# A change to a kernel

A Trainium2 kernel in raw Bass. Each change is traced through the code before it is run; then its result is given, and at the end why.

## The inputs

From the reference program:

~~~python
D_MODEL = 1024
BATCH = 1
SEQ = 1024
DEPTH = 1
HEAD_DIM = 64
POOL_WINDOWS = (2, 4, 8, 16)
POOL_GROUP = 64
POOL_WIDTH = POOL_GROUP * len(POOL_WINDOWS)
ATTN_CONFIGS = ((128, 1), (512, 4), (2048, 16))
HEADS_PER_GROUP = 4
N_ATTN_HEADS = HEADS_PER_GROUP * len(ATTN_CONFIGS)
ATTN_WIDTH = N_ATTN_HEADS * HEAD_DIM
MIX_WIDTH = POOL_WIDTH + ATTN_WIDTH
IN_PROJ_WIDTH = POOL_WIDTH + 3 * ATTN_WIDTH
ATTN_BLOCK = 64
PEER_HEADS = 8
PEER_N_KEYS = 128
PEER_N_EXPERTS = PEER_N_KEYS * PEER_N_KEYS
PEER_HALF = 128
PEER_QUERY_DIM = 2 * PEER_HALF
PEER_TOPK = 16
PEER_CHUNK = 128
RMS_EPS = 1e-6
NEG_INF = -1e30
kernel_name = "hybrid_pool_dilated_alibi_peer_block"
_drawn_inputs = setup_inputs
def setup_inputs(seed: int = 0) -> dict:
    key = jax.random.key(seed)
    ks = jax.random.split(key, 12)
    f32 = jnp.float32
    x = jax.random.normal(ks[0], (BATCH, SEQ, D_MODEL), f32)
    g_mix = 1.0 + 0.02 * jax.random.normal(ks[1], (DEPTH, D_MODEL), f32)
    w_in = jax.random.normal(ks[2], (DEPTH, D_MODEL, IN_PROJ_WIDTH), f32) * D_MODEL ** -0.5
    w_pool = jax.random.normal(ks[3], (DEPTH, len(POOL_WINDOWS), POOL_GROUP, POOL_GROUP), f32) * POOL_GROUP ** -0.5
    pool_scale = 1.0 + 0.02 * jax.random.normal(ks[4], (DEPTH, POOL_WIDTH), f32)
    w_out = jax.random.normal(ks[5], (DEPTH, MIX_WIDTH, D_MODEL), f32) * MIX_WIDTH ** -0.5
    g_ffn = 1.0 + 0.02 * jax.random.normal(ks[6], (DEPTH, D_MODEL), f32)
    w_peer_q = jax.random.normal(ks[7], (DEPTH, D_MODEL, PEER_HEADS * PEER_QUERY_DIM), f32) * D_MODEL ** -0.5
    peer_subkeys = jax.random.normal(ks[8], (DEPTH, PEER_HEADS, 2, PEER_N_KEYS, PEER_HALF), f32) * PEER_HALF ** -0.5
    peer_u = jax.random.normal(ks[9], (DEPTH, PEER_N_EXPERTS, D_MODEL), f32) * D_MODEL ** -0.5
    peer_v = jax.random.normal(ks[10], (DEPTH, PEER_N_EXPERTS, D_MODEL), f32) * PEER_HEADS ** -0.5
    g_final = 1.0 + 0.02 * jax.random.normal(ks[11], (D_MODEL,), f32)
    return {"x": x, "g_mix": g_mix, "w_in": w_in, "w_pool": w_pool, "pool_scale": pool_scale,
            "w_out": w_out, "g_ffn": g_ffn, "w_peer_q": w_peer_q, "peer_subkeys": peer_subkeys,
            "peer_u": peer_u, "peer_v": peer_v, "g_final": g_final}
def setup_inputs(seed=0):
    import zlib
    import numpy as np
    out = dict(_drawn_inputs(seed))
    spreads = {}
    factors = {'g_mix': 3.025, 'pool_scale': 9.841, 'g_final': 7.991, 'g_ffn': 8.0}
    for name, (base, spread) in spreads.items():
        noise = np.random.default_rng([zlib.crc32(name.encode()), seed]).standard_normal(out[name].shape)
        drawn = base * np.exp(spread * noise) if base else spread * noise
        out[name] = __import__('jax').numpy.asarray(drawn.astype(out[name].dtype))
    for name, factor in factors.items():
        out[name] = (out[name] * factor).astype(out[name].dtype)
    return out
~~~

## The kernel

This version passes the check below. Parts that the changes do not touch are left out, as marked.

~~~python
import concourse.bass as bass
from concourse import mybir
from contextlib import ExitStack
F32 = mybir.dt.float32
F32R = mybir.dt.float32r
U32 = mybir.dt.uint32
ALU = mybir.AluOpType
ACT = mybir.ActivationFunctionType
AX = mybir.AxisListType
P = 128
D = 1024
S = 1024
KC = D // P
NT = S // P
HALF = 512
DH = 64
GROUPS = 3
DIL = (1, 4, 16)
NRES = DIL
SPAN = 64
# ... lines 21 to 23 left out
NK = 128
FAR = 3.0e38
IN_PIECES = 2 + 6 * GROUPS
OUT_PIECES = KC
Q_PIECES = 2 * PH
W_OUT0 = IN_PIECES
# ... lines 30 to 34 left out
HT = (4, DT - 4)
# ... lines 36 to 38 left out
GR = 4
# ... lines 40 to 42 left out
A2_BODIES = U_STEPS - STRIPS
B0 = A_BODIES + A2_BODIES
C0 = B0 + STRIPS
V_STEPS1 = BODIES - C0
# ... lines 47 to 52 stand in the diff
        return [(r * SPAN, SPAN) for r in range(NRES[2])]
    length = S // NRES[g]
    out = []
    for r in range(NRES[g]):
        for x in range(length // P + 1):
            lo, hi = max(x * P - SPAN, 0), min(x * P + SPAN, length)
            out.append((r * length + lo, hi - lo))
    return out
def window(g, b):
    if g == 2:
        return b * P, 0, P, [(b, P)]
    per = S // NRES[g] // P
    r, x = b // per, b % per
    lo = SPAN if x == 0 else 0
    hi = 2 * P - SPAN if x == per - 1 else 2 * P
    return b * P - SPAN + lo, lo, hi - lo, [(r * (per + 1) + x, P - lo), (r * (per + 1) + x + 1, hi - P)]
def by_residue(ap, g, r0, nr, l0, nl):
    n = NRES[g]
    return ap.rearrange("p (l r) -> p r l", r=n)[:, r0:r0 + nr, l0:l0 + nl]
def build(nc, x, g_mix, w_in, w_pool, pool_scale, w_out, g_ffn, w_q, subkeys, u, u_rows, v, g_final,
          ident_c, iota_c, bias01_c, bias2_c, sel_c, edge_c, inv_c, out):
    ctx = ExitStack()
    with ctx:
        base = (nc.sbuf_base + 63) // 64 * 64
        def at(name, kb, shape, dt=F32):
            return nc.alloc_sbuf_tensor_at(name, shape, dt, offset=base + int(kb * 1024))
        def sem(name):
            return ctx.enter_context(nc.semaphore(name))
        h_hi = at("h_hi", 0, [P, KC, S], F32R)
        h_lo = at("h_lo", 32, [P, KC, S], F32R)
        xs = at("xs", 64, [P, NT, D])
        ot = at("ot", 64, [P, 2 * GROUPS, S])
        pmix = at("pmix", 88, [P, 2, S])
        w_raw = at("w_raw", 96, [P, 2, 1024])
        w_hi = at("w_hi", 104, [P, 2, 1024], F32R)
        w_lo = at("w_lo", 112, [P, 2, 1024], F32R)
# ... lines 89 to 100 stand in the diff
        inv = at("inv", 127.8125, [P, 2])
        xn = at("xn", 128, [P, 2, D])
        bias01 = at("bias01", 128, [P, 8, 2 * P])
        bias2 = at("bias2", 136, [P, 4, P])
        qt = [at(f"qt{s}", 138 + 28 * s, [P, 2, S]) for s in range(2)]
        kt = [at(f"kt{s}", 146 + 28 * s, [P, 2, S]) for s in range(2)]
        vt = [at(f"vt{s}", 154 + 28 * s, [P, 12, 4 * DH]) for s in range(2)]
        sc = at("sc", 194, [P, 2, 2, 2 * P])
        pr = at("pr", 198, [P, 2, 2, 2 * P])
        pt = at("pt", 202, [P, 2, 4, P])
        PADW = S + 16
# ... lines 112 to 122 stand in the diff
        ix1 = at("ix1", 162, [P, NT, PH, 2, TOP], U32)
        ix1f = at("ix1f", 170, [P, NT, PH, 2, TOP])
        cand = at("cand", 178, [P, PH, TOP * TOP])
        eq = at("eq", 186, [P, PH, TOP, TOP])
# ... lines 127 to 137 left out
        rows = at("rows", 182, [P, GR, D])
# ... lines 139 to 147 left out
        v_hi = at("v_hi", 64, [P, VJ, D], F32R)
        v_lo = at("v_lo", 80, [P, VJ, D], F32R)
        a_hi = at("a_hi", 96, [P, VJ, HALF], F32R)
        a_lo = at("a_lo", 104, [P, VJ, HALF], F32R)
        prod = at("prod", 112, [P, 2, HALF])
        zero = at("zero", 116, [P, HALF], F32R)
        y = at("y", 138, [P, NT, D])
        yo = at("yo", 170, [P, 2, D])
        bank = [ctx.enter_context(nc.psum_tensor(f"bank{k}", [P, HALF], F32)) for k in range(8)]
        act_d = nc.dram_tensor("act_d", [NK, P, DS], F32).ap()
        g_d = nc.dram_tensor("g_d", [STRIPS, P, NK, TW], F32).ap()
# ... lines 159 to 164 stand in the diff
        raw_in = [sem("raw_in0"), sem("raw_in1")]
        hi_done = sem("hi_done")
        lo_done = sem("lo_done")
# ... lines 168 to 174 left out
        pj_done = sem("pj_done")
        pj_free = sem("pj_free")
# ... lines 177 to 179 left out
        pool_ev = sem("pool_ev")
        qk_done = sem("qk_done")
        s_done = sem("s_done")
# ... lines 183 to 185 left out
        pv_done = sem("pv_done")
        ot_ev = sem("ot_ev")
        st_done = sem("st_done")
        st_ev = sem("st_ev")
        al_st = sem("al_st")
        al_e = sem("al_e")
        bc_done = sem("bc_done")
        bc_mul = sem("bc_mul")
        mx_hi = sem("mx_hi")
        mx_lo = sem("mx_lo")
# ... lines 196 to 242 left out
        def bcast_row(row):
            return bass.AP(tensor=row.tensor, offset=row.offset, ap=[[0, P]] + [list(a) for a in row.ap[-1:]])
        PIECE_BANKS = [2, 4]
        for g in range(GROUPS):
            for _ in range(4):
                PIECE_BANKS.append(PIECE_BANKS[-1] + 2)
            PIECE_BANKS += [PIECE_BANKS[-1] + len(v_tiles(g))] * 2
        PJ_G = [PIECE_BANKS[2 + 6 * g + 5] for g in range(GROUPS)]
        PJ_IN = PIECE_BANKS[-1]
# ... lines 252 to 257 stand in the diff
            sp.dma_start(gain[:, :], bcast_row(g_mix)).then_inc(gain_in, 16)
# ... lines 259 to 265 stand in the diff
                        sp.dma_start(dst, src).then_inc(cst_in, 16)
            def load_piece(n, src):
                if n >= 2:
                    sp.wait_ge(lo_done, n - 1)
                sp.dma_start(w_raw[:, n % 2, :], src).then_inc(raw_in[n % 2], 16)
            for n in range(IN_PIECES):
                load_piece(n, win_d[n])
                if n == 2:
                    sp.wait_ge(xt_done, LO_BANKS)
                    sp.dma_start(bias01[:, :, :], bias01_c).then_inc(bias_in, 16)
                    sp.dma_start(bias2[:, :, :], bias2_c).then_inc(bias_in, 16)
# ... lines 277 to 282 stand in the diff
                if i < 2:
                    load_piece(W_Q0 + i, wq_d[i])
            for i in range(NT):
# ... lines 286 to 318 left out
            def loads(hf, it, s):
                sp.dma_start(v_raw[:, s, :, :], v[bass.ds(it * (2 * VJ) + VJ * s, VJ), :, :]
                             .rearrange("j p d -> p j d")).then_inc(v_in[s], 16)
                t0, n = hf * HALF, HT[hf] * P
# ... lines 323 to 348 left out
        def _(pool):
            def lower(n, dst, hi):
                pool.wait_ge(hi_done, n + 1)
                nc.gpsimd.tensor_tensor(dst, w_raw[:, n % 2, :], hi, ALU.subtract).then_inc(lo_done, 1)
# ... lines 353 to 359 stand in the diff
                pool.wait_ge(hi_done, it * 2 + (W_U0 + s + 1))
                nc.gpsimd.tensor_tensor(w_lo[:, s, :], w_raw[:, s, :], w_hi[:, s, :],
                                        ALU.subtract).then_inc(lo_done, 1)
# ... lines 363 to 390 left out
            for hf in range(2):
                with pool.Fori(0, NG2) as it:
                    for s in range(2):
                        for j in range(VJ):
# ... lines 395 to 398 left out
                            nc.gpsimd.tensor_tensor(v_lo[:, j, :], v_raw[:, s, j, :], v_hi[:, j, :],
                                                    ALU.subtract).then_inc(vl_done, 1)
# ... lines 401 to 403 left out
        def _(act):
            def upper(n, dst):
                act.wait_ge(raw_in[n % 2], 16 * (n // 2 + 1))
                nc.scalar.activation(dst, w_raw[:, n % 2, :], ACT.Copy).then_inc(hi_done, 1)
            def upper_slot(n, m):
                if m >= 2:
                    act.wait_ge(pj_done, PIECE_BANKS[m - 2])
                upper(n, w_hi[:, n % 2, :])
            def norm_stats(k, i):
# ... lines 413 to 415 left out
                nc.scalar.activation(xn[:, i % 2, :], xs[:, i, :], ACT.Square,
                                     accum_out=ss[:, k, i:i + 1]).then_inc(ss_done, 1)
                act.wait_ge(rs_done, 2 * n + 1)
                nc.scalar.activation(std[:, k, i:i + 1], rstd[:, k, i:i + 1], ACT.Sqrt).then_inc(std_done, 1)
            def norm_upper(k, i):
                for c in range(2):
                    n = k * LO_BANKS + 2 * i + c
                    act.wait_ge(xt_done, n + 1)
                    nc.scalar.activation(h_hi[:, 4 * c:4 * c + 4, i * P:(i + 1) * P],
                                         bank[(4 if k else 0) + (2 * i + c) % 4][:, :]
                                         .rearrange("p (k t) -> p k t", k=4), ACT.Copy).then_inc(hh_done, 1)
# ... lines 427 to 435 left out
            def take(dst, src_of, scale=1.0):
                n = pj[0]
                act.wait_ge(pj_done, n + 1)
                nc.scalar.activation(dst, src_of(bank[n % 4]), ACT.Copy, scale=scale).then_inc(pj_free, 1)
# ... lines 440 to 445 left out
            def exps(g, k):
                n = g * UNITS + k
                c, b = k // NT, k % NT
                _, lo, w, _ = window(g, b)
                for e in range(2):
                    if e == 0:
                        act.wait_ge(s_done, 2 * n + 2)
# ... lines 453 to 458 left out
            def projections(g):
# ... lines 460 to 462 left out
                if g == 2:
                    act.wait_ge(pv_done, UNITS)
                for q in range(4):
                    n = 2 + 6 * g + q
                    dst = (qt if q < 2 else kt)[g % 2][:, q % 2, :].rearrange("p (r l) -> p r l", r=n_res)
# ... lines 468 to 473 left out
                for j, (_, rows) in enumerate(v_tiles(g)):
                    dst = vt[0][SPAN * (j % 2):SPAN * (j % 2) + rows, j // 2, :] if g == 2 else vt[g][0:rows, j, :]
                    take(dst, lambda b: b[0:rows, 0:4 * DH])
# ... lines 477 to 481 left out
            for _ in projections(0):
                pass
            for g in range(1, GROUPS):
# ... lines 485 to 512 stand in the diff
                act.wait_ge(x1_done, 2 * i + 2)
                norm_stats(1, i)
                if i:
# ... lines 516 to 528 left out
            def chunk(it, s, first, ahead):
# ... lines 530 to 535 left out
                if ahead:
                    act.wait_ge(raw_in[s], it * 16 + 16 * (W_U0 // 2 + 2))
                    nc.scalar.activation(w_hi[:, s, :], w_raw[:, s, :], ACT.Copy).then_inc(hi_done, 1)
# ... lines 539 to 548 left out
            def strip(it, s2, first):
                if not first:
                    act.wait_ge(g_out[s2], it * 16)
                for s in range(2):
                    for q in range(4):
                        n = 4 * s + q
                        act.wait_ge(gp_done, it * 16 + (8 * s2 + n + 1))
                        nc.scalar.activation(g_st[:, s2, :, 4 * n:4 * n + 4],
                                             bank[4 + n % 2][:, :].rearrange("p (t j) -> p j t", t=4),
                                             ACT.Copy).then_inc(gs_done, 1)
# ... lines 559 to 573 left out
            def upper_v(hf, it, s, j, first):
# ... lines 575 to 579 left out
                nc.scalar.activation(v_hi[:, j, :], v_raw[:, s, j, :], ACT.Copy).then_inc(vh_done, 1)
                act.wait_ge(pd_done, it * (2 * VJ) + (n + 1))
                n = HT[hf] * P
                nc.scalar.activation(a_hi[:, j, 0:n], prod[:, j % 2, 0:n], ACT.Copy).then_inc(ah_done, 1)
# ... lines 584 to 591 left out
            for i in range(NT):
# ... lines 593 to 598 left out
                nc.scalar.activation(yo[:, i % 2, :], y[:, i, :] if i < DT else ya[:, :], ACT.Square,
                                     accum_out=ss[:, 2, i:i + 1]).then_inc(ss_done, 1)
                act.wait_ge(rs_done, 2 * (2 * NT + i) + 1)
                nc.scalar.activation(std[:, 2, i:i + 1], rstd[:, 2, i:i + 1], ACT.Sqrt).then_inc(std_done, 1)
        @block.vector
        def _(dve):
            V = nc.vector
            def norm_scale(k, i, src, dst, done):
                n = k * NT + i
                dve.wait_ge(ss_done, n + 1)
                V.tensor_scalar(rstd[:, k, i:i + 1], ss[:, k, i:i + 1], 1.0 / D, EPS, ALU.mult,
                                ALU.add).then_inc(rs_done, 1)
                dve.wait_ge(std_done, n + 1)
                V.reciprocal(rstd[:, k, i:i + 1], std[:, k, i:i + 1]).then_inc(rs_done, 1)
                dve.wait_ge(rs_done, 2 * n + 2)
                V.scalar_tensor_tensor(out=dst, in0=src, scalar=rstd[:, k, i:i + 1], in1=gain[:, :],
                                       op0=ALU.mult, op1=ALU.mult).then_inc(done, 1)
            def norm_lower(k, i):
                for c in range(2):
                    n = k * LO_BANKS + 2 * i + c
                    dve.wait_ge(hh_done, n + 1)
                    cols = slice(i * P, (i + 1) * P)
                    V.tensor_tensor(h_lo[:, 4 * c:4 * c + 4, cols],
                                    bank[(4 if k else 0) + (2 * i + c) % 4][:, :].rearrange("p (k t) -> p k t", k=4),
                                    h_hi[:, 4 * c:4 * c + 4, cols], ALU.subtract).then_inc(hl_done, 1)
            dve.wait_ge(gain_in, 16)
            for i in range(NT):
                norm_scale(0, i, xs[:, i, :], xn[:, i % 2, :], xn_done)
                if i:
# ... lines 628 to 639 stand in the diff
                step(V.tensor_tensor(pb_[:, 0:n1], pp[:, c, 0:n1], pp[:, c, 1:n1 + 1], ALU.add))
                if c == 0:
                    step(V.tensor_tensor(pa[64:128, 0, 0:n2], pb_[64:128, 0:n2], pb_[64:128, 2:n2 + 2], ALU.add))
                    parts = ((0, 64, pb_[0:64, 7:7 + S]), (64, 128, pa[64:128, 0, 6:6 + S]))
                else:
                    step(V.tensor_tensor(pa[:, 1, 0:n2], pb_[:, 0:n2], pb_[:, 2:n2 + 2], ALU.add))
                    step(V.tensor_tensor(pb_[:, 0:n4], pa[:, 1, 0:n4], pa[:, 1, 4:n4 + 4], ALU.add))
                    step(V.tensor_tensor(pa[64:128, 1, 0:n8], pb_[64:128, 0:n8], pb_[64:128, 8:n8 + 8], ALU.add))
                    parts = ((0, 64, pb_[0:64, 4:4 + S]), (64, 128, pa[64:128, 1, 0:S]))
                for a, b, sums in parts:
                    dst = pmix[a:b, c, :]
# ... lines 651 to 654 left out
            for c in range(2):
                for hf in range(2):
                    n = 2 * c + hf
                    dve.wait_ge(pool_mm, n + 1)
                    V.tensor_scalar(pmix[:, c, hf * HALF:(hf + 1) * HALF], bank[6 + n % 2][:, :],
                                    pscale[:, c:c + 1], None, ALU.mult).then_inc(pool_ev, 1)
            def scores(g, k):
                n = g * UNITS + k
                c, b = k // NT, k % NT
                _, lo, w, _ = window(g, b)
                dve.wait_ge(qk_done, n + 1)
                if n >= 2:
# ... lines 667 to 673 stand in the diff
                n = g * UNITS + k
                dve.wait_ge(pt_done, n + 1)
                if n >= 2:
                    dve.wait_ge(pv_done, n - 1)
                tiles = window(g, k % NT)[3]
                for j, (_, rows) in enumerate(tiles):
                    src = bank[6][0:rows, :].rearrange("p (e j q) -> p e j q", e=2, j=2)[:, :, j, :]
                    dst = pt[0:rows, n % 2, :, :].rearrange("p (e j) q -> p e j q", e=2)[:, :, j, :]
                    ins = V.tensor_copy(dst, src)
                ins.then_inc(pt_ev, 1)
            def attn_out(g, k):
                n = g * UNITS + k
                c, b = k // NT, k % NT
                dve.wait_ge(pv_done, n + 1)
                per = S // NRES[g]
                if per >= P:
                    dst = by_residue(ot[:, 2 * g + c, :], g, b * P // per, 1, b * P % per, P)
# ... lines 691 to 745 stand in the diff
                V.tensor_tensor(h_lo[:, 2 + n // 2, cols], ot[:, n // 2, cols], h_hi[:, 2 + n // 2, cols],
                                ALU.subtract).then_inc(mx_lo, 1)
            dve.wait_ge(gain_in, 32)
            for i in range(NT):
                dve.wait_ge(x_in[i], 32)
                for hf in range(2):
                    n = 2 * i + hf
                    dve.wait_ge(op_done, n + 1)
                    cols = slice(hf * HALF, (hf + 1) * HALF)
                    V.tensor_tensor(xs[:, i, cols], bank[n % 4][:, :], xs[:, i, cols], ALU.add).then_inc(x1_done, 1)
# ... lines 756 to 765 left out
            for hp in range(Q_PIECES):
                h, half = hp // 2, hp % 2
                for q in range(2):
                    n = 2 * hp + q
                    dve.wait_ge(sc_done, n + 1)
                    src = [bank[4 + n % 4][:, t * NK:(t + 1) * NK] for t in range(4)]
# ... lines 772 to 780 left out
                    for t in range(4):
                        last = V.max_index(idx[t][:, 8:16], val[t][:, 8:16], rest[t])
                    group([last])
            for t in range(NT):
# ... lines 785 to 793 left out
                V.tensor_tensor(route[:, 2, t, :].rearrange("p (h k) -> p h k", h=PH), top2[:, :, :],
                                top2[:, :, 0:1].broadcast_to([P, PH, TOP]), ALU.subtract).then_inc(g_ask, 1)
# ... lines 796 to 815 left out
            V.tensor_tensor(gate, gate, gsum[:, 1, :, :].unsqueeze(3).broadcast_to([P, NT, PH, TOP]),
                            ALU.mult).then_inc(route_done, 1)
            def dots(it):
                for r in range(GR):
                    dve.wait_ge(row_in[r], it * 16 + 16)
                    V.tensor_tensor_reduce(rows[:, r, :], rows[:, r, :], xn[:, DT % 2, :], 1.0, 0.0, ALU.mult,
                                           ALU.add, uh4[:, r:r + 1]).then_inc(row_used, 1)
# ... lines 823 to 825 left out
            def add_rows(it):
                V.tensor_copy(w4[:, :], uh[:, bass.ds(it * GR, GR)]).then_inc(w4_cp, 1)
                dve.wait_ge(w4_cp, it + 1)
                for r in range(GR):
                    dve.wait_ge(row_in[r], it * 16 + 16 * (U_STEPS + 1))
                    V.scalar_tensor_tensor(out=ya[:, :], in0=rows[:, r, :], scalar=w4[:, r:r + 1], in1=ya[:, :],
                                           op0=ALU.mult, op1=ALU.add).then_inc(row_used, 1)
# ... lines 833 to 835 left out
            for n in range(6):
                w = HT[n % 2] * P
                dve.wait_ge(rt_done, n + 1)
                V.tensor_copy(route_t[:, n // 2, n % 2 * HALF:n % 2 * HALF + w], bank[4 + n % 4][:, 0:w]).then_inc(rt_ev, 1)
# ... lines 840 to 863 left out
            V.tensor_tensor(uh[:, :], uh[:, :], route[:, 2, DT, :], ALU.mult).then_inc(uh_gate, 1)
# ... lines 865 to 870 left out
            def gated(hf, it, s, j, first):
# ... lines 872 to 878 left out
                V.tensor_tensor(prod[:, j % 2, 0:w].rearrange("p (b t) -> p b t", t=TW),
                                a_raw[:, s, j, 0:w].rearrange("p (b t) -> p b t", t=TW),
                                g_raw[:, s, 0:w // TW, j * TW:(j + 1) * TW], ALU.mult).then_inc(pd_done, 1)
            def lower_a(hf, it, n, j):
                w = HT[hf] * P
                dve.wait_ge(ah_done, it * (2 * VJ) + (n + 1))
                V.tensor_tensor(a_lo[:, j, 0:w], prod[:, j % 2, 0:w], a_hi[:, j, 0:w],
                                ALU.subtract).then_inc(al_done, 1)
# ... lines 887 to 893 left out
            def add_residual(hf):
                for n in range(2 * HT[hf]):
                    i, c = 4 * hf + n // 2, n % 2
                    cols = slice(c * HALF, (c + 1) * HALF)
                    V.tensor_tensor(y[:, i, cols], y[:, i, cols], bank[n][:, :], ALU.add).then_inc(y_done, 1)
# ... lines 899 to 913 left out
        def _(pe):
            def both_halves(lhs_hi, lhs_lo, banks, done, n=HALF, between=None):
                for k in range(KC):
# ... lines 917 to 924 left out
                    if between is not None:
                        between(k)
            def norm_turn(k, i):
                n0 = k * NT + i
                pe.wait_ge(xn_done, n0 + 1)
                for c in range(2):
                    n = k * LO_BANKS + 2 * i + c
                    if 2 * i + c >= 4:
                        pe.wait_ge(hl_done, n - 3)
                    for q in range(4):
                        kc = 4 * c + q
# ... lines 936 to 942 stand in the diff
            pj = [0]
            def project(n):
                pe.wait_ge(lo_done, n + 1)
                b = pj[0]
                if b >= 4:
                    pe.wait_ge(pj_free, b - 2)
                both_halves(w_hi[:, n % 2, :], w_lo[:, n % 2, :], [bank[b % 4], bank[(b + 1) % 4]], pj_done)
                pj[0] = b + 2
            def project_v(g, j):
                n = 6 + 6 * g
                first, rows = v_tiles(g)[j]
                per = S // NRES[g]
                b = pj[0]
                pe.wait_ge(lo_done, n + 2)
                pe.wait_ge(pj_free, b - 3)
                for k in range(KC):
                    rhs = [w[:, k // 4, :].rearrange("p (k n) -> p k n", k=4)[:, k % 4, :] for w in (w_hi, w_lo)]
                    lhs = []
                    for h in (h_hi, h_lo):
                        lhs.append(by_residue(h[:, k, :], g, first // per, 1, first % per, rows)[:, 0, :])
                    dst = bank[b % 4][0:rows, 0:4 * DH]
                    pe.matmul(dst, lhs[0], rhs[0], start=(k == 0), stop=False)
                    pe.matmul(dst, lhs[0], rhs[1], start=False, stop=False)
                    ins = pe.matmul(dst, lhs[1], rhs[0], start=False, stop=(k == KC - 1))
                ins.then_inc(pj_done, 1)
                pj[0] = b + 1
            def projection_step(g, k):
                if k < 4:
                    project(2 + 6 * g + k)
                else:
                    for j in range(2 * (k - 4), min(2 * (k - 4) + 2, len(v_tiles(g)))):
                        project_v(g, j)
            def qk(g, k):
# ... lines 976 to 986 stand in the diff
                n = g * UNITS + k
                pe.wait_ge(p_done, n + 1)
                if n:
                    pe.wait_ge(pt_ev, n)
                _, lo, _, tiles = window(g, k % NT)
                for e in range(2):
                    for j, (_, rows) in enumerate(tiles):
                        c0 = lo if j == 0 else P
                        ins = pe.transpose(bank[6][0:rows, (2 * e + j) * P:(2 * e + j + 1) * P],
                                           pr[:, n % 2, e, c0:c0 + rows], ident[:, :])
                ins.then_inc(pt_done, 1)
            def pv(g, k):
                n = g * UNITS + k
                c = k // NT
                pe.wait_ge(pt_ev, n + 1)
                if n:
                    pe.wait_ge(ot_ev, n)
                tiles = window(g, k % NT)[3]
                for e in range(2):
                    for j, (tile, rows) in enumerate(tiles):
                        ins = pe.matmul(bank[7][DH * e:DH * e + DH, 0:P],
                                        vt[g % 2][0:rows, tile, (2 * c + e) * DH:(2 * c + e + 1) * DH],
                                        pt[0:rows, n % 2, 2 * e + j, :], start=(j == 0), stop=(j == len(tiles) - 1))
                ins.then_inc(pv_done, 1)
            project(0)
            project(1)
            for k in range(4 + (len(v_tiles(0)) + 1) // 2):
                projection_step(0, k)
            pool_steps = (8, 18)
            for c in range(2):
                pe.wait_ge(pool_st, pool_steps[c])
                for hf in range(2):
                    if c:
                        pe.wait_ge(pool_ev, hf + 1)
                    for a in (0, DH):
                        ins = pe.matmul(bank[6 + hf][a:a + DH, :], wpool[a:a + DH, c, :],
# ... lines 1023 to 1058 stand in the diff
                if i >= 2:
                    pe.wait_ge(x1_done, 2 * i - 2)
                toks = slice(i * P, (i + 1) * P)
                for k in range(KC):
# ... lines 1063 to 1073 stand in the diff
                if i:
                    norm_turn(1, i - 1)
            norm_turn(1, NT - 1)
            def key_scores(hp):
                pe.wait_ge(pj_free, PJ_IN + 2 * hp + 2)
                for q in range(2):
# ... lines 1080 to 1082 left out
                    for t in range(4):
                        ins = pe.matmul(bank[4 + n % 4][:, t * NK:(t + 1) * NK],
# ... lines 1085 to 1096 left out
            def chunk(it, s, first, between=None):
                pe.wait_ge(lo_done, it * 2 + (W_U0 + s + 1))
                if first:
                    pe.wait_ge(pj_free, PJ_ALL)
# ... lines 1101 to 1163 left out
def kernel(x, g_mix, w_in, w_pool, pool_scale, w_out, g_ffn, w_peer_q, peer_subkeys, peer_u, peer_v, g_final):
# ... lines 1165 to 1170 left out
    def cols(c0):
# ... lines 1172 to 1181 left out
    ins = {
# ... lines 1183 to 1191 left out
        "u": arr(np.asarray(peer_u)[0].reshape(NK, NK, KC, P).transpose(1, 3, 2, 0)).reshape(NK, P, 1024),
        "u_rows": arr(np.asarray(peer_u)[0].reshape(NK, NK, D).transpose(1, 0, 2)).reshape(NK * NK, D),
        "v": arr(np.asarray(peer_v)[0].reshape(NK, NK, D).transpose(1, 0, 2)),
        "g_final": arr(np.asarray(g_final).reshape(1, D)),
    }
    slopes = (2.0 ** (-8.0 * np.arange(1, 13) / 12)).astype(np.float32)
    q = np.arange(P)[:, None]
    rel = np.abs(np.arange(2 * P)[None, :] - SPAN - q)
    bias01 = np.stack([np.where(rel <= SPAN, slopes[h] * (DIL[h // 4] * rel).astype(np.float32), np.float32(1e30))
                       for h in range(8)], axis=1).astype(np.float32)
# ... lines 1202 to 1210 stand in the diff
    for g, w in enumerate((2, 4, 8, 16)):
        rows = slice(DH * (g % 2), DH * (g % 2) + DH)
        n = np.clip(t + w // 2, 0, S) - np.clip(t - w // 2, 0, S)
        edge[rows, g // 2, :] = (1.0 / n).astype(np.float32)
        inv[rows, g // 2] = 1.0 / w
    ins |= {"ident_c": np.eye(P, dtype=np.float32),
            "iota_c": np.ascontiguousarray(np.broadcast_to(np.arange(P, dtype=np.float32), (P, P))),
            "bias01_c": arr(bias01), "bias2_c": arr(bias2), "sel_c": sel, "edge_c": edge, "inv_c": inv}
    nc = bacc.Bacc("TRN2", target_bir_lowering=False, num_devices=1)
    aps = {n: nc.dram_tensor(f"in_{n}", a.shape, mybir.dt.from_np(a.dtype), kind="ExternalInput").ap()
# ... lines 1221 to 1225 left out
~~~

## The check

Each version is built for the chip and then run in the instruction-level simulator with its race detector on. The run must end, and the outputs must be finite and agree with the reference within bounds. A version can fail by a data race, a semaphore race, a deadlock, NaN or inf, wrong values, a read of memory that it has not written, or a refusal by the build. The simulator fills memory that was never written with NaN and refuses most reads of bytes that still belong to an earlier tile.

## Change 1, to the kernel above

~~~diff
--- before.py
+++ after.py
@@ -47,6 +47,8 @@
 NG2 = NK // 8
 assert U_STEPS - V_STEPS1 == NG2
 VJ = 4
+QT = S // 4
+WO_EARLY = 3
 UNITS = 16
 def v_tiles(g):
     if g == 2:
@@ -89,12 +91,12 @@
         gain = at("gain", 120, [P, D])
         ident = at("ident", 124, [P, P])
         iota = at("iota", 124.5, [P, P])
-        stat_nm = at("stat_nm", 125, [P, GROUPS, NT, 4])
-        stat_den = at("stat_den", 125.375, [P, GROUPS, NT, 4])
-        ss = at("ss", 125.75, [P, 3, NT])
-        std = at("std", 125.875, [P, 3, NT])
-        rstd = at("rstd", 126, [P, 3, NT])
-        sel = at("sel", 126.125, [4, 2, P])
+        stats = at("stats", 125, [P, 2, P])
+        stat_nm, stat_den = [stats[:, k, 0:GROUPS * NT * 4].rearrange("p (g b h) -> p g b h", g=GROUPS, b=NT)
+                             for k in range(2)]
+        ss = at("ss", 126, [P, 3, NT])
+        std = at("std", 126.125, [P, 3, NT])
+        rstd = at("rstd", 126.25, [P, 3, NT])
         wpool = at("wpool", 127.125, [P, 2, DH])
         pscale = at("pscale", 127.625, [P, 2])
         edge = at("edge", 127.6875, [P, 2, 16])
@@ -112,11 +114,10 @@
         pp = at("pp", 166, [P, 2, PADW])
         pa = at("pa", 174.125, [P, 2, PADW])
         pb_ = at("pb_", 182.25, [P, PADW])
-        lt = at("lt", 138, [4, 2, GROUPS, S])
-        mn = at("mn", 162, [4, S])
-        den = at("den", 166, [4, S])
-        wo_hi = at("wo_hi", 138, [P, KC, D], F32R)
-        wo_lo = at("wo_lo", 170, [P, KC, D], F32R)
+        lt = at("lt", 104, [P, 2, GROUPS, QT])
+        mn = at("mn", 110, [P, 2, QT])
+        sel = at("sel", 128, [P, 4, 2, P])
+        wo = [at(f"wo{k}", base, [P, 2, D], F32R) for k, base in enumerate((166, 174, 182, 142, 150, 158, 190, 198))]
         sk = at("sk", 138, [P, 2 * PH, NK])
         q2 = at("q2", 146, [P, 2, S])
         top1 = at("top1", 154, [P, NT, PH, 2, TOP])
@@ -159,6 +160,8 @@
         x1_d = nc.dram_tensor("x1_d", [NT, P, D], F32).ap()
         cst_in = sem("cst_in")
         bias_in = sem("bias_in")
+        sel_in = sem("sel_in")
+        stat_pad = sem("stat_pad")
         gain_in = sem("gain_in")
         x_in = [sem(f"x_in{i}") for i in range(NT)]
         sk_in = sem("sk_in")
@@ -252,6 +255,11 @@
         for _ in range(Q_PIECES):
             PIECE_BANKS.append(PIECE_BANKS[-1] + 2)
         PJ_ALL = PIECE_BANKS[-1]
+        AL_LESS, AL_ALL = 4, 12
+        def score_bank(n):
+            return 0 if n >= (GROUPS - 1) * UNITS and n % 2 else 4
+        def stat_place(kind, g):
+            return (2 + kind, g * QT) if g < GROUPS - 1 else (5, kind * QT)
         LO_BANKS = 2 * NT
         @block.sync
         def _(sp):
@@ -259,7 +267,7 @@
             for i in range(NT):
                 sp.dma_start(xs[:, i, :], x_t[i]).then_inc(x_in[i], 16)
                 if i == 1:
-                    consts = ((ident[:, :], ident_c), (iota[:, :], iota_c), (sel[:, :, :], sel_c),
+                    consts = ((ident[:, :], ident_c), (iota[:, :], iota_c),
                               (wpool[:, :, :], w_pool), (pscale[:, :], pool_scale), (edge[:, :, :], edge_c),
                               (inv[:, :], inv_c))
                     for dst, src in consts:
@@ -277,6 +285,9 @@
                     sp.dma_start(gain[:, :], bcast_row(g_ffn)).then_inc(gain_in, 16)
             for n in range(OUT_PIECES):
                 load_piece(W_OUT0 + n, wout_d[n])
+                if n == 1:
+                    sp.wait_ge(s_done, 2 * 2 * UNITS)
+                    sp.dma_start(sel[:, :, :, :], sel_c).then_inc(sel_in, 16)
             sp.wait_ge(mx_lo, 2 * GROUPS * 2 + 4)
             for i in range(NT):
                 sp.dma_start(xs[:, i, :], x_t[i]).then_inc(x_in[i], 16)
@@ -353,7 +364,7 @@
             for n in range(IN_PIECES):
                 lower(n, w_lo[:, n % 2, :], w_hi[:, n % 2, :])
             for n in range(OUT_PIECES):
-                lower(W_OUT0 + n, wo_lo[:, n, :], wo_hi[:, n, :])
+                lower(W_OUT0 + n, wo[n][:, 1, :], wo[n][:, 0, :])
             for n in range(Q_PIECES):
                 lower(W_Q0 + n, w_lo[:, n % 2, :], w_hi[:, n % 2, :])
             def lower_u(it, s):
@@ -485,28 +496,34 @@
                 work = projections(g)
                 for k in range(UNITS):
                     exps(g - 1, k)
-                    for _ in range(2):
+                    for _ in range(2 if k else 0):
                         next(work, None)
                 for _ in work:
                     pass
+            act.wait_ge(pj_done, PJ_IN)
             for k in range(UNITS):
                 exps(GROUPS - 1, k)
+                if k in (2, 3, 5, 6):
+                    n = (2, 3, 5, 6).index(k)
+                    act.wait_ge(pool_ev, 4)
+                    cols = slice(n % 2 * HALF, (n % 2 + 1) * HALF)
+                    nc.scalar.activation(h_hi[:, n // 2, cols], pmix[:, n // 2, cols], ACT.Copy).then_inc(mx_hi, 1)
+                if k in (4, 8, 12):
+                    if k == 4:
+                        act.wait_ge(pv_done, (GROUPS - 1) * UNITS)
+                    upper(W_OUT0 + k // 4 - 1, wo[k // 4 - 1][:, 0, :])
             act.wait_ge(pv_done, GROUPS * UNITS)
-            act.wait_ge(pj_done, PJ_IN)
-            for c in range(2):
-                for hf in range(2):
-                    act.wait_ge(pool_ev, 4)
-                    cols = slice(hf * HALF, (hf + 1) * HALF)
-                    nc.scalar.activation(h_hi[:, c, cols], pmix[:, c, cols], ACT.Copy).then_inc(mx_hi, 1)
-            act.wait_ge(al_st, 3)
+            upper(W_OUT0 + WO_EARLY, wo[WO_EARLY][:, 0, :])
+            upper(W_OUT0 + WO_EARLY + 1, wo[WO_EARLY + 1][:, 0, :])
+            act.wait_ge(al_st, AL_LESS)
             nc.scalar.activation(lt[:, 0, :, :], lt[:, 0, :, :], ACT.Exp).then_inc(al_e, 1)
+            for n in range(WO_EARLY + 2, OUT_PIECES):
+                upper(W_OUT0 + n, wo[n][:, 0, :])
             for n in range(4 * GROUPS):
                 act.wait_ge(bc_mul, n + 1)
                 cols = slice(n % 2 * HALF, (n % 2 + 1) * HALF)
                 nc.scalar.activation(h_hi[:, 2 + n // 2, cols], ot[:, n // 2, cols], ACT.Copy).then_inc(mx_hi, 1)
             act.wait_ge(bc_done, 4 * GROUPS)
-            for n in range(OUT_PIECES):
-                upper(W_OUT0 + n, wo_hi[:, n, :])
             upper_slot(W_Q0, IN_PIECES)
             upper_slot(W_Q0 + 1, IN_PIECES + 1)
             for i in range(NT):
@@ -628,12 +645,13 @@
                     norm_lower(0, i - 1)
             norm_lower(0, NT - 1)
             V.memset(pp[:, :, :], 0.0).then_inc(pool_pad, 1)
+            V.memset(stats[:, :, GROUPS * NT * 4:P], 1.0).then_inc(stat_pad, 1)
             st = [0]
             def step(ins, sem_=pool_st, count=st):
                 ins.then_inc(sem_, 1)
                 count[0] += 1
                 dve.wait_ge(sem_, count[0])
-            dve.wait_ge(cst_in, 16 * 7)
+            dve.wait_ge(cst_in, 16 * 6)
             for c in range(2):
                 dve.wait_ge(pj_free, 2 * c + 2)
                 n1, n2, n4, n8 = PADW - 1, PADW - 3, PADW - 7, PADW - 15
@@ -667,7 +685,7 @@
                     dve.wait_ge(p_done, n - 1)
                 for e in range(2):
                     table = bias2[:, 2 * c + e, :] if g == 2 else bias01[:, 4 * g + 2 * c + e, lo:lo + w]
-                    V.tensor_tensor_reduce(sc[:, n % 2, e, lo:lo + w], bank[4 + e][:, 0:w],
+                    V.tensor_tensor_reduce(sc[:, n % 2, e, lo:lo + w], bank[score_bank(n) + e][:, 0:w],
                                            table, 1.0, FAR, ALU.add, ALU.min,
                                            stat_nm[:, g, b, 2 * c + e:2 * c + e + 1]).then_inc(s_done, 1)
             def probs_out(g, k):
@@ -691,55 +709,60 @@
                 else:
                     dst = by_residue(ot[:, 2 * g + c, :], g, b * P // per, P // per, 0, per)
                 V.tensor_copy(dst, bank[7][:, 0:P].rearrange("p (r l) -> p r l", l=min(per, P))).then_inc(ot_ev, 1)
-            def stats_out(g):
-                for n in range(4):
-                    m = 4 * g + n
-                    hf = n % 2
+            def quarter(kind, g):
+                b, c0 = stat_place(kind, g)
+                return bank[b][:, c0:c0 + QT].rearrange("p (r s) -> p s r", r=NRES[g])
+            def natural(ap, g):
+                return ap.rearrange("p (s r) -> p s r", r=NRES[g])
+            dve.wait_ge(bias_in, 32)
+            for n in range(GROUPS * UNITS + 2):
+                if n < GROUPS * UNITS:
+                    scores(n // UNITS, n % UNITS)
+                if 1 <= n <= GROUPS * UNITS:
+                    probs_out((n - 1) // UNITS, (n - 1) % UNITS)
+                if n >= 2:
+                    attn_out((n - 2) // UNITS, (n - 2) % UNITS)
+                m = n - (GROUPS - 1) * UNITS - 4
+                if 0 <= m < 8 and m % 2 == 0:
+                    m //= 2
+                    if m == 0:
+                        dve.wait_ge(pj_done, PJ_IN)
                     dve.wait_ge(st_done, m + 1)
-                    if m == 0:
-                        dve.wait_ge(pv_done, GROUPS * UNITS)
-                    row = lt[0:4, n // 2, g, :]
-                    if g == 0:
-                        dst, src = row[:, hf * HALF:(hf + 1) * HALF], bank[4 + n % 2][0:4, :]
-                    else:
-                        dst = by_residue(row, g, hf * NRES[g] // 2, NRES[g] // 2, 0, S // NRES[g])
-                        src = bank[4 + n % 2][0:4, :].rearrange("p (r l) -> p r l", r=NRES[g] // 2)
-                    V.tensor_copy(dst, src).then_inc(st_ev, 1)
-            dve.wait_ge(bias_in, 32)
+                    V.tensor_copy(natural(lt[:, m // 2, m % 2, :], m % 2), quarter(m // 2, m % 2)).then_inc(st_ev, 1)
+                if 0 <= m - 8 < 4:
+                    m -= 8
+                    cols = slice(m % 2 * HALF, (m % 2 + 1) * HALF)
+                    dve.wait_ge(mx_hi, m + 1)
+                    V.tensor_tensor(h_lo[:, m // 2, cols], pmix[:, m // 2, cols], h_hi[:, m // 2, cols],
+                                    ALU.subtract).then_inc(mx_lo, 1)
+            al = [0]
+            dve.wait_ge(st_ev, 4)
+            step(V.tensor_tensor(mn[:, 0, :], lt[:, 0, 0, :], lt[:, 0, 1, :], ALU.min), al_st, al)
+            dve.wait_ge(st_done, 6)
+            last = GROUPS - 1
+            step(V.tensor_tensor(natural(mn[:, 0, :], last), natural(mn[:, 0, :], last), quarter(0, last), ALU.min),
+                 al_st, al)
+            low2 = mn[:, 0, :].unsqueeze(1).broadcast_to([P, 2, QT])
+            step(V.tensor_tensor(lt[:, 0, 0:2, :], low2, lt[:, 0, 0:2, :], ALU.subtract), al_st, al)
+            step(V.tensor_tensor(natural(lt[:, 0, last, :], last), natural(mn[:, 0, :], last), quarter(0, last),
+                                 ALU.subtract), al_st, al)
+            assert al[0] == AL_LESS
+            dve.wait_ge(al_e, 1)
+            step(V.tensor_tensor(lt[:, 1, 0:2, :], lt[:, 1, 0:2, :], lt[:, 0, 0:2, :], ALU.mult), al_st, al)
+            step(V.tensor_tensor(natural(lt[:, 1, last, :], last), natural(lt[:, 0, last, :], last),
+                                 quarter(1, last), ALU.mult), al_st, al)
+            step(V.tensor_tensor(mn[:, 1, :], lt[:, 1, 0, :], lt[:, 1, 1, :], ALU.add), al_st, al)
+            step(V.tensor_tensor(mn[:, 1, :], mn[:, 1, :], lt[:, 1, 2, :], ALU.add), al_st, al)
+            step(V.reciprocal(mn[:, 0, :], mn[:, 1, :]), al_st, al)
             for g in range(GROUPS):
-                for k in range(UNITS + 2):
-                    if k < UNITS:
-                        scores(g, k)
-                    if 1 <= k <= UNITS:
-                        probs_out(g, k - 1)
-                    if k >= 2:
-                        attn_out(g, k - 2)
-            for g in range(GROUPS):
-                stats_out(g)
-            al = [0]
-            dve.wait_ge(st_ev, 4 * GROUPS)
-            nm_t, den_t = lt[:, 0, :, :], lt[:, 1, :, :]
-            step(V.tensor_tensor(mn[:, :], nm_t[:, 0, :], nm_t[:, 1, :], ALU.min), al_st, al)
-            step(V.tensor_tensor(mn[:, :], mn[:, :], nm_t[:, 2, :], ALU.min), al_st, al)
-            step(V.tensor_tensor(nm_t, mn[:, :].unsqueeze(1).broadcast_to([4, GROUPS, S]), nm_t, ALU.subtract), al_st, al)
-            dve.wait_ge(al_e, 1)
-            step(V.tensor_tensor(den_t, den_t, nm_t, ALU.mult), al_st, al)
-            step(V.tensor_tensor(den[:, :], den_t[:, 0, :], den_t[:, 1, :], ALU.add), al_st, al)
-            step(V.tensor_tensor(den[:, :], den[:, :], den_t[:, 2, :], ALU.add), al_st, al)
-            step(V.reciprocal(mn[:, :], den[:, :]), al_st, al)
-            step(V.tensor_tensor(nm_t, nm_t, mn[:, :].unsqueeze(1).broadcast_to([4, GROUPS, S]), ALU.mult), al_st, al)
+                step(V.tensor_tensor(lt[:, 0, g, :], lt[:, 0, g, :], mn[:, 0, :], ALU.mult), al_st, al)
+            assert al[0] == AL_ALL
             dve.wait_ge(ot_ev, GROUPS * UNITS)
             for n in range(4 * GROUPS):
                 cols = slice(n % 2 * HALF, (n % 2 + 1) * HALF)
                 dve.wait_ge(bc_done, n + 1)
                 V.tensor_tensor(ot[:, n // 2, cols], ot[:, n // 2, cols], bank[n % 4][:, :],
                                 ALU.mult).then_inc(bc_mul, 1)
-            for c in range(2):
-                for hf in range(2):
-                    cols = slice(hf * HALF, (hf + 1) * HALF)
-                    dve.wait_ge(mx_hi, 2 * c + hf + 1)
-                    V.tensor_tensor(h_lo[:, c, cols], pmix[:, c, cols], h_hi[:, c, cols],
-                                    ALU.subtract).then_inc(mx_lo, 1)
             for n in range(4 * GROUPS):
                 cols = slice(n % 2 * HALF, (n % 2 + 1) * HALF)
                 dve.wait_ge(mx_hi, 4 + n + 1)
@@ -936,7 +959,7 @@
                         ins = pe.transpose(bank[(4 if k else 0) + (2 * i + c) % 4][:, q * P:(q + 1) * P],
                                            xn[:, i % 2, kc * P:(kc + 1) * P], ident[:, :])
                     ins.then_inc(xt_done, 1)
-            pe.wait_ge(cst_in, 16 * 7)
+            pe.wait_ge(cst_in, 16 * 6)
             for i in range(NT):
                 norm_turn(0, i)
             pe.wait_ge(hl_done, LO_BANKS)
@@ -976,11 +999,13 @@
                 n = g * UNITS + k
                 c, b = k // NT, k % NT
                 k0, _, w, _ = window(g, b)
-                if n:
+                if n and score_bank(n) == score_bank(n - 1):
                     pe.wait_ge(s_done, 2 * n)
+                elif n:
+                    pe.wait_ge(s_done, 2 * n - 2)
                 for e in range(2):
                     rows = slice(DH * e, DH * e + DH)
-                    ins = pe.matmul(bank[4 + e][:, 0:w], qt[g % 2][rows, c, b * P:(b + 1) * P],
+                    ins = pe.matmul(bank[score_bank(n) + e][:, 0:w], qt[g % 2][rows, c, b * P:(b + 1) * P],
                                     kt[g % 2][rows, c, k0:k0 + w], start=True, stop=True)
                 ins.then_inc(qk_done, 1)
             def turn(g, k):
@@ -1023,36 +1048,56 @@
                                         pa[a:a + DH, c, 8 + hf * HALF:8 + (hf + 1) * HALF], start=True, stop=True)
                     ins.then_inc(pool_mm, 1)
             pe.wait_ge(pool_ev, 4)
-            for g in range(GROUPS):
-                pe.wait_ge(pj_free, PJ_G[g])
-                qk(g, 0)
-                for k in range(UNITS):
-                    turn(g, k)
-                    if k + 1 < UNITS:
-                        qk(g, k + 1)
-                    if k:
-                        pv(g, k - 1)
-                    if g + 1 < GROUPS and k < 4 + (len(v_tiles(g + 1)) + 1) // 2:
-                        projection_step(g + 1, k)
-                pv(g, UNITS - 1)
-            for m in range(4 * GROUPS):
-                g, n = m // 4, m % 4
-                if m == 0:
+            def turn_stats(kind, g):
+                per, steps = S // NRES[g], S // NRES[g] // 4
+                runs = min(P, steps)
+                nq = max(min(P, per) // runs, 1)
+                b_, c0 = stat_place(kind, g)
+                pick = ident[:, :].rearrange("p (r q l) -> p q r l", q=nq, l=runs)
+                for b in range(NT):
+                    t0 = b * P % per
+                    for q in range(nq):
+                        Q = t0 // steps + q
+                        c = c0 + b * P // per * steps + t0 % steps
+                        ins = pe.matmul(bank[b_][32 * Q:32 * Q + 32, c:c + P // nq],
+                                        stats[:, kind, 4 * (g * NT + b):4 * (g * NT + b) + 32], pick[:, q],
+                                        start=True, stop=True)
+                ins.then_inc(st_done, 1)
+            pe.wait_ge(pj_free, PJ_G[0])
+            qk(0, 0)
+            asked = 1
+            for n in range(GROUPS * UNITS):
+                g, k = n // UNITS, n % UNITS
+                turn(g, k)
+                while asked < min(n + (3 if n + 1 >= (GROUPS - 1) * UNITS else 2), GROUPS * UNITS):
+                    if asked % UNITS == 0:
+                        pe.wait_ge(pj_free, PJ_G[asked // UNITS])
+                    qk(asked // UNITS, asked % UNITS)
+                    asked += 1
+                if n:
+                    pv((n - 1) // UNITS, (n - 1) % UNITS)
+                if g + 1 < GROUPS and k < 4 + (len(v_tiles(g + 1)) + 1) // 2:
+                    projection_step(g + 1, k)
+                m = n - (GROUPS - 1) * UNITS - 2
+                if 0 <= m < 8 and m % 2 == 0:
+                    if m == 0:
+                        pe.wait_ge(stat_pad, 1)
+                    turn_stats(m // 4, m // 2 % 2)
+            pv(GROUPS - 1, UNITS - 1)
+            for kind in range(2):
+                if kind == 0:
                     pe.wait_ge(s_done, 2 * GROUPS * UNITS)
-                if m >= 2:
-                    pe.wait_ge(st_ev, m - 1)
-                stat = (stat_nm, stat_den)[n // 2]
-                for q in range(4):
-                    ins = pe.transpose(bank[4 + n % 2][0:4, q * P:(q + 1) * P], stat[:, g, 4 * (n % 2) + q, :],
-                                       ident[:, :])
-                ins.then_inc(st_done, 1)
-            pe.wait_ge(al_st, 8)
+                turn_stats(kind, GROUPS - 1)
+            pe.wait_ge(sel_in, 16)
             for n in range(4 * GROUPS):
+                g, c = n // 4, n // 2 % 2
+                pe.wait_ge(al_st, AL_ALL - GROUPS + 1 + g)
                 if n >= 4:
                     pe.wait_ge(bc_mul, n - 3)
-                g, c = n // 4, n // 2 % 2
-                pe.matmul(bank[n % 4][:, :], sel[0:4, c, :], lt[0:4, 0, g, n % 2 * HALF:(n % 2 + 1) * HALF],
-                          start=True, stop=True).then_inc(bc_done, 1)
+                for q in range(2):
+                    ins = pe.matmul(bank[n % 4][:, q * QT:(q + 1) * QT], sel[:, 2 * (n % 2) + q, c, :],
+                                    lt[:, 0, g, :], start=True, stop=True)
+                ins.then_inc(bc_done, 1)
             for i in range(NT):
                 if i == 0:
                     pe.wait_ge(bc_mul, 4 * GROUPS)
@@ -1063,11 +1108,11 @@
                     if i == 0:
                         pe.wait_ge(mx_lo, 2 * k + 2)
                         pe.wait_ge(lo_done, W_OUT0 + k + 1)
-                    for lhs, rhs in ((h_hi, wo_hi), (h_hi, wo_lo), (h_lo, wo_hi)):
+                    for lhs, rhs in ((h_hi, 0), (h_hi, 1), (h_lo, 0)):
                         for h in range(2):
                             ins = pe.matmul(bank[(2 * i + h) % 4][:, :], lhs[:, k, toks],
-                                            rhs[:, k, h * HALF:(h + 1) * HALF], start=(k == 0 and rhs is wo_hi
-                                                                                      and lhs is h_hi),
+                                            wo[k][:, rhs, h * HALF:(h + 1) * HALF],
+                                            start=(k == 0 and rhs == 0 and lhs is h_hi),
                                             stop=(k == KC - 1 and lhs is h_lo))
                             if k == KC - 1 and lhs is h_lo:
                                 ins.then_inc(op_done, 1)
@@ -1202,9 +1247,10 @@
     k = np.arange(P)[None, :]
     bias2 = np.stack([np.where(q // 64 == k // 64, slopes[8 + h] * (DIL[2] * np.abs(q - k)).astype(np.float32),
                                np.float32(1e30)) for h in range(4)], axis=1).astype(np.float32)
-    sel = np.zeros((4, 2, P), np.float32)
+    sel = np.zeros((P, 4, 2, P), np.float32)
     for h in range(4):
-        sel[h, h // 2, DH * (h % 2):DH * (h % 2) + DH] = 1.0
+        for quarter in range(4):
+            sel[32 * quarter + h, quarter, h // 2, DH * (h % 2):DH * (h % 2) + DH] = 1.0
     edge = np.zeros((P, 2, 16), np.float32)
     inv = np.zeros((P, 2), np.float32)
     t = np.concatenate([np.arange(8), np.arange(S - 8, S)])
~~~

### Trace

1. Hunks in order.
 - Constants `QT = 256`, `WO_EARLY = 3`.
 - `stats` [P,2,128] at 125 replaces `stat_nm`/`stat_den`, which become views of columns 0..95. `ss`, `std` and `rstd` move to 126 and up.
 - `lt` goes to 104, `mn` to 110, `sel` to 128 with shape [P,4,2,P]. `wo` becomes eight 8 KiB buffers; `den` goes.
 - New semaphores `sel_in`, `stat_pad`; helpers `score_bank` and `stat_place`.
 - sync: `sel` leaves the constants (7 loads become 6) and loads after piece 1 of w_out.
 - gpsimd: the w_out lower halves go to `wo[n][:, 1, :]`.
 - scalar: pool-mix copies and `upper(W_OUT0 + ..)` are interleaved with `exps(2, k)`.
 - vector: a pad memset of `stats`; one 50-trip loop; alpha arithmetic on [P, ..., 256].
 - tensor: `qk` uses two bank pairs in group 2; `turn_stats` uses matmuls in place of transposes; the broadcast uses K = 128; the output projection reads `wo[k]`.
 - host: `sel` gets four quarters.

2. Space of the small tensors. `stats` takes 2*128*4 = 1024 bytes, 125..126. `ss`, `std` and `rstd` take 96 bytes each at 126, 126.125 and 126.25, ending below `wpool` at 127.125. They are disjoint.

3. Does `lt` at 104..110 with `mn` at 110..112 overwrite live `w_hi` (104..112)? The first `lt` write comes after `dve.wait_ge(pj_done, PJ_IN)`, so every projection that reads `w_hi` has completed. The next writer, `upper_slot(W_Q0, ...)`, sits behind `act.wait_ge(bc_done, 4 * GROUPS)`. Ordered on both sides.

4. `sel` at 128..132 lies over `bias01` (128..136). The load follows `sp.wait_ge(s_done, 2 * 2 * UNITS)`, which is 64, so groups 0 and 1 have finished with `bias01`; group 2 reads `bias2` at 136. The reader waits `sel_in` 16. Closed.

5. `wo[0..2]` at 166..190 cover `qt[1]`, `kt[1]`, `vt[1]` of group 1. The scalar engine waits `pv_done` 32 at k = 4, which is all pv of groups 0 and 1. The other five overlap group 2's tiles, `sc`, `pr` and `pt`, and follow `pv_done` 48. Nothing is lost.

6. Score banks. For n = 33, 35, .. banks 0 and 1, for even n banks 4 and 5. `qk(38)` differs in bank from `qk(37)` and waits `s_done` 2*38-2 = 74, so scores 0..36 have drained. That covers n = 36, the last user of banks 4 and 5. Banks 0..3 are free of projections after `pj_free` PJ_G[2] before `qk(32)`. `stat_place` puts groups 0 and 1 in banks 2 and 3, and group 2 in bank 5 only after `s_done` 96. No bank clash is seen.

7. `turn_stats` shapes. g = 0: per = 1024, steps = 256, runs = 128, nq = 1. For b = 2, t0 = 256 and Q = 1, c = 0. g = 1: per 256, steps 64, runs 64, nq = 2. For b = 1, t0 = 128 and Q = 2, 3, c = 0, width 64. g = 2: per 64, steps 16, runs 16, nq = 4, c = 32b, width 32. Columns fill 256 in each case, and outputs start at 32Q with 32 rows, which is a legal column tile. The placement agrees with `quarter`.

8. What does the stationary operand read? It is `stats[:, kind, 4 * (g * NT + b):4 * (g * NT + b) + 32]`: 32 columns where only the first 4 are wanted. The last window, g = 2 and b = 7, is columns 92..123. Columns 96..123 are set by `V.memset(stats[:, :, GROUPS * NT * 4:P], 1.0)`, and PE waits `stat_pad` 1. So group 2's spill is covered. Group 0's last window, 28..59, spills into group 1, whose statistics are complete by n = 34.

9. Group 1's windows spill into group 2. b = 1 reads 36..67, b = 7 reads 60..91. Group 2's columns are 64 + 4b' + 2c + e. Who has written them when `turn_stats(0, 1)` runs? On PE, m = n - 34, and m = 2 gives `turn_stats(0, 1)` at n = 36. In `scores`, `c, b = k // NT, k % NT`, so group 2 units n = 32..39 write only c = 0, columns 64+4b' and 65+4b'. Columns 66 and 67 (c = 1, b' = 0) are first written by scores(40).

10. Could scores(40) already have run? It needs `qk_done` 41. At n = 36 the bound on `asked` is n + 3 = 39, so only `qk` 32..38 has been issued, and `turn_stats` stands ahead of `qk(40)` in PE program order. So columns 66, 67, 70, 71 and so on are unwritten on every schedule. No printed line initialises them: the memset starts at column 96, and earlier tensors at 125..126 are only the statistics themselves. Two vector-engine neighbours, scores(37) and scores(38), also write columns 84, 85, 88 and 89 while windows b = 6 and 7 read them. `turn(36)` and the wait of 74 order only scores through 36, so a race accompanies this.

11. Does the garbage matter? If the read were let through, with the NaN fill output rows 30 and 31 of each quarter block for b = 1 would become NaN in bank 2, columns 256 and up. The vector engine copies all 128 partitions into `lt[:, 0, 1, :]`, then takes the minimum over all rows, and the scalar engine takes the exp over all rows. The broadcast matmul multiplies them by the zero rows of `sel`, and 0 * NaN is NaN in a contraction over 128 partitions. By the arithmetic alone, NaN in the spill would therefore reach `ot` and the output; it is not masked.

12. The same holds for kind 1: `turn_stats(1, 1)` at n = 40 reads `stat_den` columns 66.. and later, of which the c = 1 entries for b' above 0 need exps(41) onward. A second instance.

13. Remaining waits. `AL_ALL` = 12: 4 steps, 5 steps, 3 steps; the broadcast for g waits 10 + g. `mx_lo` counts 4 + 12 = 16, and the scalar `mx_hi` order is pool first. `al_st` 4 precedes the Exp and `al_e` 1 follows. At trip n = 36 the vector engine waits `st_done` 1, signalled by PE at n = 34; that statistics matmul follows `turn(34)`, which needs only earlier vector trips. No cycle is found.

14. Weighing. The unwritten read in `turn_stats(0, 1)` at b = 1 is certain on every schedule and comes before the racing columns of windows 6 and 7 within the same step. The forecast is a failure at the read of never-written `stats` columns, with a data race the next likeliest report.

Verdict before the run: it reads memory that it has not written, or goes out of bounds (chance of passing: 6 in 100).

### Result

The version failed with a data race.

~~~text
PsumBankConflict: PSUM bank conflict (core 0): PE WRITE(bank2) and the earlier DVE READ(bank2) both use PSUM bank 2, partitions 0-31, and nothing orders them: the earlier instruction is DVE instruction #320 and engine PE is only synchronized with DVE instructions through #319.
Prior Instruction I-2748 : DVE TensorCopy wait:S[st_done]>=1 out=[dt.float32@lt_83_set:[[1536, 128], [1, 256]]] in=[dt.float32@bank2_set:[[512, 128], [1, 256]]]  update:S[st_ev]++1
Current Instruction I-7517 :  PE Matmult out=[dt.float32@bank2_set+256:[[512, 32], [1, 64]]] in=[dt.float32@ident_58_set:[[128, 128], [1, 64]], dt.float32@stats_60_set+32:[[256, 128], [1, 32]]] start_tensor_calc=True stop_tensor_calc=True tile_size=(128, 32) tile_position=(0, 0) 
~~~

## Trying a fix

Step 6's "No bank clash is seen" is wrong. I-2748 is the copy of `quarter(0, 0)` in trip 36: it reads bank 2, columns 0..255, after `st_done` 1. I-7517 is the first matmul of `turn_stats(0, 1)`, at `bank2_set+256`. Columns differ, the bank does not; PE knows DVE only through #319, and the copy is #320. `stat_place`, giving both groups one bank, set this off. Banks 0, 1, 4 to 7 are busy, so here PE is made to await `st_ev` 1, and `st_ev` 3 before `turn_stats(1, 1)` reuses bank 3. Bank 5 is read only after both its writes. Steps 9, 10 and 12 name a second fault still ahead: group 1's windows read group 2's columns, unwritten or being written. Each group therefore needs its own initialised pad.

~~~diff
--- before.py
+++ after.py
@@ -92,7 +92,6 @@
         ident = at("ident", 124, [P, P])
         iota = at("iota", 124.5, [P, P])
-        stats = at("stats", 125, [P, 2, P])
-        stat_nm, stat_den = [stats[:, k, 0:GROUPS * NT * 4].rearrange("p (g b h) -> p g b h", g=GROUPS, b=NT)
-                             for k in range(2)]
+        stats = [at("stat_nm", 125, [P, GROUPS, 64]), at("stat_den", 126.375, [P, GROUPS, 64])]
+        stat_nm, stat_den = [a[:, :, 0:NT * 4].rearrange("p g (b h) -> p g b h", b=NT) for a in stats]
         ss = at("ss", 126, [P, 3, NT])
         std = at("std", 126.125, [P, 3, NT])
@@ -646,5 +645,6 @@
             norm_lower(0, NT - 1)
             V.memset(pp[:, :, :], 0.0).then_inc(pool_pad, 1)
-            V.memset(stats[:, :, GROUPS * NT * 4:P], 1.0).then_inc(stat_pad, 1)
+            for a in stats:
+                V.memset(a[:, :, NT * 4:64], 1.0).then_inc(stat_pad, 1)
             st = [0]
             def step(ins, sem_=pool_st, count=st):
@@ -1061,5 +1061,5 @@
                         c = c0 + b * P // per * steps + t0 % steps
                         ins = pe.matmul(bank[b_][32 * Q:32 * Q + 32, c:c + P // nq],
-                                        stats[:, kind, 4 * (g * NT + b):4 * (g * NT + b) + 32], pick[:, q],
+                                        stats[kind][:, g, 4 * b:4 * b + 32], pick[:, q],
                                         start=True, stop=True)
                 ins.then_inc(st_done, 1)
@@ -1082,5 +1082,7 @@
                 if 0 <= m < 8 and m % 2 == 0:
                     if m == 0:
-                        pe.wait_ge(stat_pad, 1)
+                        pe.wait_ge(stat_pad, 2)
+                    elif m % 4:
+                        pe.wait_ge(st_ev, m // 2)
                     turn_stats(m // 4, m // 2 % 2)
             pv(GROUPS - 1, UNITS - 1)
~~~

The waits order each bank's copy before its next matmul. Trips 36 and 40 need only PE work issued earlier, so no cycle appears. A window now ends at column 59 of its group's 64, inside columns finished or set to 1.0. Each tensor takes 768 bytes: 125..125.75, and 126.375..127.125, exactly up to `wpool` in space the old `sel` held. The remaining risk is a left-out user of that space or a later fault not yet reached; a pass is likelier. Chance of passing: 83 in 100.

The patched version passed the check.

The pass confirms that ordering each drain before the bank's next matmul removes the conflict; that the patched version was run on no chip leaves hardware unshown. The two waits cure the fault. PE can no longer start group 1's half of bank 2 or 3 while group 0's half is being drained; the packing stays. The pads answer the spill of steps 9, 10 and 12, but no run tested them alone.

## Why change 1 failed

The deciding rule, in the Trainium skill's PSUM page and the message, is by bank and 32-partition quadrant, even at disjoint columns. Before the change PE alternated banks 4 and 5 and waited `pe.wait_ge(st_ev, m - 1)` before reusing one. The change dropped that wait. The page measured `PSUM_COLLISION` with wrong read data, so on a chip the drain can read wrong data when the two overlap.

The trace in hindsight. Step 6 checked where `stat_place` puts the quarters against scores and projections, and did not ask whether PE writes one half of a bank while the vector engine drains the other. Step 13 even set down the deciding numbers, `st_done` 1 at trip 36, but tested them only for a cycle. Searching PE for a wait on `st_ev` would have shown the pair.

The spill in steps 9 and 10 recounts correctly: b = 1 reads columns 36..67, and 66 and 67 await scores(40). No run shows it, since the failing run stopped at b = 0. In the patched version a window ends at column 59 of its own group at most, so it cannot reach another group.

Step 14 forecast the wrong fault first: it weighed the spill at b = 1 only against windows 6 and 7, while the bank conflict already stands at b = 0 of the same step.

To carry over. When a change packs several matmul results into one PSUM bank and 32-partition quadrant and drains them one by one, check that each drain waits for the last matmul into that bank and quadrant, or that the next matmul there waits for the drain; disjoint columns do not separate them.
